# A change to a kernel

A Trainium2 kernel in raw Bass. Each change is traced through the code before it is run; then its result is given, and at the end why.

## The inputs

From the reference program:

~~~python
D_MODEL = 1024
BATCH = 1
SEQ = 256
DEPTH = 2
CHUNK = 64
D_HEAD = 64
QBLOCK = 128
ROPE_THETA = 10000.0
EPS = 1e-6
A_HEADS = 4
A_DV = 2 * D_HEAD
B_HEADS = 8
B_LOOKBACK = 8
B_BAND = (B_LOOKBACK + 1) * CHUNK
B_MAX_REL = 256
B_REL_SIZE = CHUNK + B_MAX_REL
C_HEADS = 4
C_DV = 2 * D_HEAD
N_BRANCH = 3
D_FF = 2816
A_QK = A_HEADS * 2 * D_HEAD
A_V = A_HEADS * A_DV
B_QKV = B_HEADS * D_HEAD
C_QK = C_HEADS * D_HEAD
C_V = C_HEADS * C_DV
SPLITS = (A_QK, A_QK, A_V, B_QKV, B_QKV, B_QKV, C_QK, C_QK, C_V, C_V, N_BRANCH * D_MODEL)
IN_COLS = sum(SPLITS)
DEPTH_2 = 1
GRID_W = 64
CTX_LEN = 256
D_MIX = D_MODEL
F_WIDTH = D_MIX // 4
N_FGROUPS = 4
FGROUP_DIM = F_WIDTH // N_FGROUPS
SSD_WIDTH = D_MIX - F_WIDTH
SSD_HEAD_DIM = 64
SSD_HEADS = SSD_WIDTH // SSD_HEAD_DIM
SSD_GROUPS = 4
HEADS_PER_GROUP = SSD_HEADS // SSD_GROUPS
D_STATE = 128
BC_WIDTH = SSD_GROUPS * D_STATE
CONV_DIM = SSD_WIDTH + 2 * BC_WIDTH
D_CONV = 7
CHUNK_2 = 128
XBC_OFF = F_WIDTH + SSD_WIDTH
def setup_inputs(seed=0):
    out = dict(first_inputs(seed))
    for name, value in second_inputs(seed + 1).items():
        if name != "x":
            out[name + "_2"] = value
    return out
def setup_inputs(seed=0):
    import zlib
    import numpy as np
    out = dict(_drawn_inputs(seed))
    spreads = {}
    factors = {'ffn1_norm': 3.332,
     'a_q_norm': 4.504,
     'a_k_norm': 4.52,
     'a_lambda_q1': 4.159,
     'a_subln': 4.328,
     'b_q_norm': 8.0,
     'b_k_norm': 8.0,
     'c_out_norm': 16.975,
     'ffn2_norm': 4.953,
     'b_ada_2': 13.679,
     'g_post_mix_2': 23.712,
     'g_post_ffn_2': 23.832,
     'conv_b_2': 46.529,
     'd_skip_2': 46.222,
     'g_ssd_2': 23.336,
     'a_lambda_q2': 3.685,
     'b_rel_bias': 3.731,
     'ctx_2': 8.0,
     'c_ctx_2': 7.156,
     'g_pre_mix_2': 7.481,
     'g_pre_ffn_2': 6.224,
     'a_log_2': 3.793}
    for name, (base, spread) in spreads.items():
        noise = np.random.default_rng([zlib.crc32(name.encode()), seed]).standard_normal(out[name].shape)
        drawn = base * np.exp(spread * noise) if base else spread * noise
        out[name] = __import__('jax').numpy.asarray(drawn.astype(out[name].dtype))
    for name, factor in factors.items():
        out[name] = (out[name] * factor).astype(out[name].dtype)
    return out
~~~

## The kernel

This version passes the check below. Parts that the changes do not touch are left out, as marked.

~~~python
import math
from contextlib import ExitStack
import numpy as np
import concourse.bass as bass
from concourse import mybir
F32 = mybir.dt.float32
F32R = mybir.dt.float32r
ALU = mybir.AluOpType
ACT = mybir.ActivationFunctionType
AX = mybir.AxisListType
P = 128
D = 1024
KT = D // P
S = 256
ST = S // P
DEPTH = 2
DFF = 2816
FC = DFF // P
FI = FC // 2
HD = 64
# ... lines 21 to 26 stand in the diff
GATE0 = PROJ0 + 2 * NGRP
NGATE = 12
BR0 = GATE0 + NGATE
WOUT0 = BR0 + 6
# ... lines 31 to 38 left out
NS = 5
# ... lines 40 to 55 left out
    after = {}
# ... lines 57 to 79 left out
        self.eng, self.sem, self.n = eng, sem, 0
# ... lines 81 to 100 left out
ROW = 64
NH = 12
NG = 4
XC = 6
NCONV = 14
AH, BH, CH = 4, 8, 4
LOWEST = -43.0
ACT_SET = "natural_log_exp_and_others"
NEG = -1.0e30
RB = 258
def build_program(nc, t):
# ... lines 112 to 124 left out
    raw = sb("raw", [P, NS, SLAB])
    wlo = at("wlo", [P, NS, SLAB], F32R, ring0)
    whi = sb("whi", [P, NS, SLAB], F32R)
    xT = sb("xT", [P, KT, S])
    gains_all = sb("gains_all", [P, 3 * DEPTH * KT])
# ... lines 130 to 132 left out
    ident = sb("ident", [P, P])
    ones = sb("ones", [P, P])
    cvec = sb("cvec", [P, 2 * KT])
# ... lines 136 to 170 left out
    sq = at("sq", [P, KT, S], F32, t0)
# ... lines 172 to 183 left out
    h1hi = sb("h1hi", [P, KT, S], F32R)
# ... lines 185 to 189 left out
    rope_cos = sb("rope_cos", [P, ST, HD])
    rope_sin = sb("rope_sin", [P, ST, HD])
    cosg = sb("cosg", [P, ST, 2, HD])
    sing = sb("sing", [P, ST, 2, HD])
    decay = sb("decay", [P, CH, S])
# ... lines 195 to 268 left out
    ps = ctx.enter_context(nc.psum_tensor("ps", [P, 8, 512], F32))
    ps_flat = ps[:, :, :].rearrange("p b n -> p (b n)")
    def sem(name):
        return ctx.enter_context(nc.semaphore(name))
    landed = [sem(f"slab_landed{s}") for s in range(NS)]
    hi_done = [sem(f"slab_hi_done{s}") for s in range(NS)]
# ... lines 275 to 285 stand in the diff
    out_stored = sem("out_stored")
    gx_ready, h_hi_ready, h_lo_ready, sq_ready = (sem(n) for n in ("gx_ready", "h_hi_ready", "h_lo_ready", "sq_ready"))
    ssum_done, var_ready, rsq_ready, r_ready = (sem(n) for n in ("ssum_done", "var_ready", "rsq_ready", "r_ready"))
    gate_scaled, gate_evac, sig_ready, hid_ready, hid_hi_ready, hid_lo_ready = (
        sem(n) for n in ("gate_scaled", "gate_evac", "sig_ready", "hid_ready", "hid_hi_ready", "hid_lo_ready"))
    acc_done = sem("acc_done")
    x_final = sem("x_final")
    proj_evac = sem("proj_evac")
    att_full = sem("att_full")
    att_free = sem("att_free")
# ... lines 296 to 306 stand in the diff
    act_step = sem("act_step")
    tables_landed, ctx_landed = sem("tables_landed"), sem("ctx_landed")
    c_low, c_sig, c_ready = sem("c_low"), sem("c_sig"), sem("c_ready")
    mods_evac, mods_summed, rows_evac = sem("mods_evac"), sem("mods_summed"), sem("rows_evac")
    csq_ready, csum_done, cvar_ready, crsq_ready, crs_ready, cnorm_ready, cmod_ready = (
        sem(n) for n in ("csq_ready", "csum_done", "cvar_ready", "crsq_ready", "crs_ready", "cnorm_ready", "cmod_ready"))
    hc_hi_ready, hc_lo_ready = sem("hc_hi_ready"), sem("hc_lo_ready")
    cpre_evac, cconv_low, cconv_sig, cconv_silu = (sem(n) for n in ("cpre_evac", "cconv_low", "cconv_sig", "cconv_silu"))
    ctok_done, ctok_ready = sem("ctok_done"), sem("ctok_ready")
    cdt_done, csums_done, h0_ready = (
        sem(n) for n in ("cdt_done", "csums_done", "h0_ready"))
# ... lines 318 to 323 left out
        sem(n) for n in ("base_ready", "conv_ready", "conv_low", "conv_sig", "conv_silu"))
# ... lines 325 to 332 left out
        sem(n) for n in ("cb_done", "seg_ready", "yoff_done", "yoff_ready", "y_done"))
# ... lines 334 to 338 left out
    def slab_used(eng, g):
        eng.wait_ge(used[PLACE[g] % NS], PLACE[g] // NS + 1)
    def ada_used(eng, a):
        eng.wait_ge(used[ADA_PLACE[a] % NS], ADA_PLACE[a] // NS + 1)
# ... lines 343 to 347 left out
    def vec2(name):
        a, b = PC[name]
        return pc[:, a:b]
# ... lines 351 to 359 stand in the diff
                slot, n = i % NS, i // NS
                if n > 0:
                    sp.wait_ge(used[slot], n)
                sp.dma_start(raw[:, slot, :], t["w"][i]).then_inc(landed[slot], 16)
                loaded[0] += 1
# ... lines 365 to 370 stand in the diff
                if pos == PROJ0 + 2:
                    at_least(sp, br_evac, 6 * l)
                    sp.dma_start(relbias[:, :, :], t["relbias"][l]).then_inc(bias_landed, 16)
                if l == 0 and pos == FFN20 + 8:
                    for dst, src in ((ctxT, "ctx"), (pc, "pc")):
                        sp.dma_start(dst.ap(), t[src]).then_inc(ctx_landed, 16)
                if l == DEPTH - 1 and pos == FFN20 + 8:
                    sp.wait_ge(m_ready, 2 * DEPTH)
                    for dst, src in ((dft_tok, "dft_tok"), (dft_chan, "dft_chan"), (tri, "tri")):
                        sp.dma_start(dst.ap(), t[src]).then_inc(tables_landed, 16)
                load(first + pos)
        for pos in range(BLOCK2_SLABS):
            load(BLOCK2_0 + pos)
        for j in range(4):
            sp.wait_ge(x_final, j + 1)
            sp.dma_start(t["out"][:, 2 * j:2 * j + 2, :], xT[:, 2 * j:2 * j + 2, :]).then_inc(out_stored, 16)
        sp.wait_ge(out_stored, 64)
    @block.gpsimd
    def _(pool):
        step = Steps(pool, pool_step)
        def cut_lo(g):
            slot = PLACE[g] % NS
            pool.wait_ge(hi_done[slot], SPLITS[g])
            for c in (slice(0, SLAB // 2), slice(SLAB // 2, SLAB)):
                ins = pool.tensor_tensor(wlo[:, slot, c], raw[:, slot, c], whi[:, slot, c].bitcast(F32), ALU.subtract)
            ins.then_inc(lo_done[slot], 1)
# ... lines 397 to 400 left out
        for n in range(NF3):
            for j in range(1, 4):
                pool.wait_ge(sq_ready, 4 * n + j + 1)
                ins = pool.tensor_tensor(sq[:, 0:2, :], sq[:, 0:2, :], sq[:, 2 * j:2 * j + 2, :], ALU.add)
                if j < 3:
                    step.done(ins)
            ins.then_inc(sq_added, 1)
            if n == 2:
                pool.wait_ge(ctx_landed, 32)
                for k in range(4):
                    v = ctxT[:, 2 * k:2 * k + 2, :]
                    ins = pool.tensor_tensor(csq[:, 2 * k:2 * k + 2, :], v, v, ALU.mult)
                step.done(ins)
                for k in range(1, 4):
                    ins = pool.tensor_tensor(csq[:, 0:2, :], csq[:, 0:2, :], csq[:, 2 * k:2 * k + 2, :], ALU.add)
# ... lines 416 to 423 left out
        for j in range(4):
            pool.wait_ge(hc_hi_ready, j + 1)
            c = slice(2 * j, 2 * j + 2)
            pool.tensor_tensor(hlo[:, c, :], ctxT[:, c, :], hhi[:, c, :].bitcast(F32), ALU.subtract).then_inc(hc_lo_ready, 1)
        cut_lo(CTX0)
        cut_lo(CTX0 + 1)
        for j in range(N_CTX):
# ... lines 431 to 433 left out
            for h in range(2):
                c = 2 * j + h
                if 1 <= c <= 10:
                    cols = slice(h * S, (h + 1) * S)
                    dst = cxs_t[:, c - 1, :] if c <= XC else cb_t[:, c - 1 - XC, :]
                    ins = pool.tensor_tensor(dst, cpost[:, j % 2, cols], ccex[:, j % 2, cols], ALU.mult)
# ... lines 440 to 451 left out
        for p in range(5, WOUT20):
            for j in (2 * (p - 5), 2 * (p - 5) + 1):
                pool.wait_ge(conv_sig, j + 1)
                dst = xs_t[:, j, :] if j < XC else b_t[:, j - XC, :] if j < 10 else c_t[:, j - 10, :]
                pool.tensor_tensor(dst, pre[:, j % 3, :], cex[:, j % 3, :], ALU.mult).then_inc(conv_silu, 1)
# ... lines 457 to 482 left out
        for pos in range(FFN30, FFN30 + 2):
            cut_lo(b2 + pos)
    @block.scalar
    def _(act):
        step = Steps(act, act_step)
        def cut_hi(g):
            if N_SLABS <= g < CTX0:
                return
# ... lines 491 to 501 stand in the diff
            act.activation(sq[:, 2 * j:2 * j + 2, :], xT[:, 2 * j:2 * j + 2, :], ACT.Square)\
               .then_inc(sq_ready, 1)
        def sigmoid(v):
            step.done(act.activation(v, v, ACT.Exp, scale=-1.0))
            step.done(act.activation(v, v, ACT.Ln, bias=1.0))
            return act.activation(v, v, ACT.Exp, scale=-1.0)
        def ada_evacuate(a, bank):
            ada_used(act, a)
            at_least(act, mods_summed, a)
            act.activation(ada_rows[:, :], ps[:, bank, 0:256], ACT.Copy).then_inc(rows_evac, 1)
        def token_rsqrt(n, width):
            act.wait_ge(var_ready, n + 1)
            step.done(act.activation(rsq0[:, 0:width], var[:, 0:width], ACT.Ln))
            act.activation(rsq0[:, 0:width], rsq0[:, 0:width], ACT.Exp, scale=-0.5).then_inc(rsq_ready, 1)
        def softplus_exp(v):
            act.wait_ge(dt_abs, v + 1)
            act.activation(du[v], dabs[v], ACT.Exp, scale=-1.0).then_inc(dt_exp, 1)
# ... lines 519 to 521 left out
        def ffn(g0, f):
# ... lines 523 to 525 left out
            def hidden_hi(i):
# ... lines 527 to 529 left out
                act.activation(hid_hi[i % 2][:, :, :], t_hid[:, :], ACT.Copy).then_inc(hid_hi_ready, 1)
            def ctx_half(j):
                return slice(S if j == 0 else 0, S if j == N_CTX - 1 else 2 * S)
            def ctx_conv(i):
# ... lines 534 to 537 left out
                if j is not None:
# ... lines 539 to 543 left out
                    act.activation(cpre[:, j % 2, cols], ps[:, bank, cols], ACT.Copy).then_inc(cpre_evac, 1)
# ... lines 545 to 557 left out
            def ctx_tokens(i):
# ... lines 559 to 563 left out
                for h in range(2):
                    c = 2 * j + h
                    if 1 <= c <= 10:
                        q = c - 1 if c <= XC else c - 1 - XC
                        dst = (cxs_tok if c <= XC else cb_tok)[:, :, q * P:(q + 1) * P]
                        ins = act.activation(dst, ps[:, bank, h * S:(h + 1) * S].rearrange("p (t n) -> p t n", n=P), ACT.Copy)
# ... lines 570 to 573 left out
            if f == 3:
                act.wait_ge(cmod_ready, 1)
                slab_used(act, g0 - 1)
                for j in range(4):
                    c = slice(2 * j, 2 * j + 2)
                    act.activation(hhi[:, c, :], ctxT[:, c, :], ACT.Copy).then_inc(hc_hi_ready, 1)
            cut_hi(g0 + 5)
            for i in range(1, FI):
# ... lines 582 to 584 left out
                if f == 2 and i == 1:
                    act.wait_ge(cvar_ready, 1)
                    step.done(act.activation(crsq[:, :], cvar[:, :], ACT.Ln))
                    act.activation(crsq[:, :], crsq[:, :], ACT.Exp, scale=-0.5).then_inc(crsq_ready, 1)
# ... lines 589 to 591 left out
                if f == 3:
                    ctx_tokens(i)
                hidden_hi(i)
# ... lines 595 to 611 stand in the diff
            if l > 0:
                for j in range(4):
                    split_piece(n, j)
# ... lines 615 to 622 left out
            for j in range(4):
                split_piece(n + 1, j)
# ... lines 625 to 633 left out
            def group(g):
                slab_used(act, m + 2 * g + 1)
                for tt in range(ST):
                    ins = act.activation(group_out[g](tt), ps[:, 2 * (g % 2) + tt, :], ACT.Identity,
                                         scale=rscale[:, S + tt:S + tt + 1])
                ins.then_inc(proj_evac, 1)
            def head_squares(qk, dst, g):
                act.wait_ge(proj_evac, NGRP * l + g)
                act.activation(dst, qk[:, :, :, :].rearrange("p t c n -> p (t c n)"), ACT.Square).then_inc(head_sq, 1)
            def small_rsqrt(k, width):
                act.wait_ge(stats_ready, 4 * l + k + 1)
                step.done(act.activation(small[:, 32:32 + width], small[:, 0:width], ACT.Ln))
                act.activation(small[:, 32:32 + width], small[:, 32:32 + width], ACT.Exp,
                               scale=-0.5).then_inc(stats_rsq, 1)
            def evacuate(stage, dst, banks, first=2048):
                act.wait_ge(att_full, l * NATT + stage + 1)
                act.activation(dst, ps_flat[:, first:first + banks], ACT.Copy).then_inc(att_free, 1)
            def exps(k, score):
                act.wait_ge(max_ready, 4 * l + k + 1)
# ... lines 653 to 656 left out
                ins.then_inc(exps_ready, 1)
# ... lines 658 to 728 left out
            act.activation(yT_hi[:, 0:8, :], ps_flat[:, 2048:4096], ACT.Copy).then_inc(yT_hi_ready, 1)
# ... lines 730 to 737 left out
            act.activation(yT_hi[:, 8:12, :], ps_flat[:, 2048:3072], ACT.Copy).then_inc(yT_hi_ready, 1)
            cut_hi(m + 36)
            cut_hi(m + 37)
            for half in range(2):
                act.wait_ge(m_ready, 2 * l + half + 1)
                act.activation(m_hi[:, 4 * half:4 * half + 4, :], merged[:, 4 * half:4 * half + 4, :],
                               ACT.Copy).then_inc(m_hi_ready, 1)
# ... lines 745 to 757 left out
        def rsqrt2(k):
            act.wait_ge(var2_ready, k + 1)
            step.done(act.activation(rsqa[:, :], var2[:, :], ACT.Ln))
            act.activation(rsqa[:, :], rsqa[:, :], ACT.Exp, scale=-0.5).then_inc(rsq2_ready, 1)
        cut_hi(b2 + 2)
        for j in range(4):
            act.wait_ge(x_ready, 4 * NF3 - 3 + j)
            act.activation(sq[:, 2 * j:2 * j + 2, :], xT[:, 2 * j:2 * j + 2, :], ACT.Square).then_inc(sq2_ready, 1)
# ... lines 766 to 775 left out
        for d in range(2):
            src = ps[:, 4 + 2 * d:6 + 2 * d, :].rearrange("p b (g n) -> p (b g) n", n=S)[:, :, 0:192]
# ... lines 778 to 793 left out
        def tokens(q):
            act.wait_ge(tok_done, q + 1)
            dst = xs_tok[:, :, 2 * q * P:(2 * q + 2) * P] if q < 3 else b_tok[:, :, 2 * (q - 3) * P:(2 * q - 4) * P]
            act.activation(dst.rearrange("p t (c n) -> p c t n", n=P), ps[:, 6, :].rearrange("p (c t n) -> p c t n", t=ST, n=P),
                           ACT.Copy).then_inc(tok_ready, 1)
# ... lines 799 to 805 left out
        for c, (kind, j) in enumerate(ORDER):
            if c == 6:
                act.wait_ge(dft1_done, 1)
                act.activation(w1[:, :, :], ps_flat[:, 2048:3072], ACT.Copy).then_inc(w1_ready, 1)
# ... lines 810 to 816 left out
            if kind == "dt":
                wait_chunk(act, c)
                act.activation(dtT[0:24, :], ps[0:24, c % 4, 0:S], ACT.Copy).then_inc(dtT_ready, 1)
# ... lines 820 to 827 left out
            else:
                wait_chunk(act, c)
                dst = u_t[:, j, :] if j < 2 else z_t[:, j - 2, :]
                act.activation(dst, ps[:, c % 4, 0:S], ACT.Copy).then_inc(uz_evac, 1)
            if c == 7:
                act.wait_ge(dft2_done, 1)
                act.activation(u_t[:, :, :], ps[:, 6, :], ACT.Copy).then_inc(dft_ready, 1)
# ... lines 835 to 843 left out
        act.activation(hhi[:, 0:2, :], u_t[:, :, :], ACT.Copy).then_inc(ycat_hi_ready, 1)
        for j in range(XC // 2):
            act.wait_ge(y_gated, j + 1)
            act.activation(sq[:, 2 * j:2 * j + 2, :], z_t[:, 2 * j:2 * j + 2, :], ACT.Square).then_inc(sq2_ready, 1)
        rsqrt2(1)
        for j in range(1, 4):
            act.wait_ge(y_normed, j)
            act.activation(hhi[:, 2 * j:2 * j + 2, :], z_t[:, 2 * j - 2:2 * j, :], ACT.Copy).then_inc(ycat_hi_ready, 1)
        cut_hi(b2 + WOUT20 + 4)
        cut_hi(b2 + WOUT20 + 5)
        for j in range(4):
            slab_used(act, b2 + WOUT20 + j)
            act.activation(sq[:, 2 * j:2 * j + 2, :], ps[:, 4 + j, :], ACT.Square).then_inc(sq2_ready, 1)
        rsqrt2(2)
        cut_hi(b2 + FFN30 + 2)
        for j in range(4):
            act.wait_ge(x_mixed, 1 + j)
            act.activation(sq[:, 2 * j:2 * j + 2, :], xT[:, 2 * j:2 * j + 2, :], ACT.Square).then_inc(sq2_ready, 1)
# ... lines 862 to 868 left out
        for j in range(4):
# ... lines 870 to 873 left out
            act.activation(sq[:, 2 * j:2 * j + 2, :], ps[:, j, :], ACT.Square).then_inc(sq2_ready, 1)
        rsqrt2(4)
    @block.tensor
    def _(pe):
        def weights(g):
            slot = PLACE[g] % NS
            pe.wait_ge(lo_done[slot], SPLITS[g])
            return slot
        def ada(a, bank):
            slot = ADA_PLACE[a] % NS
            pe.wait_ge(landed[slot], 16 * (ADA_PLACE[a] // NS + 1))
            if a == 0:
                pe.wait_ge(c_ready, 1)
            for j in range(2):
                for kk in range(4):
                    k = 4 * j + kk
                    ins = pe.matmul(ps[32 * kk:32 * kk + 32, bank, 0:256], c_pad[:, k, :], raw[:, slot, k * 256:(k + 1) * 256],
                                    start=(j == 0), stop=(j == 1), tile_position=(0, 32 * kk))
            ins.then_inc(used[slot], 1)
# ... lines 893 to 899 left out
        def settle(bank):
            cols = ones[:, :].rearrange("p (m s n) -> p m s n", m=2, s=2)
# ... lines 902 to 907 left out
        def block3(out, slot, b, hi, lo, start, stop, skip=False):
            w_hi, w_lo = (w[:, slot, b * P:(b + 1) * P] for w in (whi, wlo))
            pe.matmul(out, w_hi, hi, start=start, stop=False, skip_group_check=skip)
            pe.matmul(out, w_lo, hi, start=False, stop=False, skip_group_check=skip)
            return pe.matmul(out, w_hi, lo, start=False, stop=stop, skip_group_check=skip)
# ... lines 913 to 919 stand in the diff
            if token_major:
                for tt in range(ST):
                    for k in range(2):
                        ins = pe.matmul(ps[:, bank, S + tt:S + tt + 1], sq[:, k, tt * P:(tt + 1) * P],
                                        ones[:, 0:1], start=(k == 0), stop=(k == 1))
            ins.then_inc(ssum_done, 1)
        def ffn(g0, f, n, h_hi, h_lo):
            def chunk(g, bank):
                slot = weights(g)
                for c in range(2):
                    for k in range(KT):
                        ins = block3(ps[:, bank, c * S:(c + 1) * S], slot, c * KT + k, h_hi[:, k, :],
                                     h_lo[:, k, :], start=(k == 0), stop=(k == KT - 1))
                ins.then_inc(used[slot], 1)
            def down(i):
                slot = weights(g0 + down_at(i))
                pe.wait_ge(hid_lo_ready, f * FI + i + 1)
                hi, lo = hid_hi[i % 2], hid_lo[i % 2]
                for k in range(2):
                    for m in range(KT):
                        ins = block3(ps[:, m // 2, (m % 2) * S:(m % 2 + 1) * S], slot, k * KT + m,
                                     hi[:, k, :], lo[:, k, :],
                                     start=(i == 0 and k == 0 and m % 2 == 0), stop=False, skip=True)
                ins.then_inc(used[slot], 1)
            def ctx_first(i):
                bank = 6 - 2 * (i % 2)
                j = ctx_of(f, i)
                if j is not None:
                    if j == 0:
                        pe.wait_ge(hc_lo_ready, 4)
                    slot = weights(CTX0 + j)
                    for c in range(1 if j == N_CTX - 1 else 2):
                        for k in range(KT):
                            ins = block3(ps[:, bank, c * S:(c + 1) * S], slot, c * KT + k, hhi[:, k, :], hlo[:, k, :],
                                         start=(k == 0), stop=(k == KT - 1))
                    ins.then_inc(used[slot], 1)
                if i == 8:
                    pe.wait_ge(dA_ready, 1)
                    pe.wait_ge(tables_landed, 16 * 3)
                    f_, b_ = slice(0, 12), slice(12, 24)
                    sums = (((GT, dAc[0][:, f_]), (ones[:, :], dAc[1][:, f_])), ((LT, dAc[0][:, b_]),),
                            ((GT, dAc[1][:, f_]),), ((LT, dAc[1][:, b_]), (ones[:, :], dAc[0][:, b_])))
                    for q, terms in enumerate(sums):
                        for t_, (lhs, rhs) in enumerate(terms):
                            ins = pe.matmul(ps[:, bank, 12 * q:12 * q + 12], lhs, rhs, start=(t_ == 0), stop=(t_ == len(terms) - 1))
                    ins.then_inc(csums_done, 1)
            def ctx_second(i):
                bank = 6 - 2 * (i % 2)
                if i == 3:
                    pe.wait_ge(cpre_evac, 2)
                    for tt in range(ST):
                        ins = pe.transpose(ps[:, bank, 24 * tt:24 * tt + 24], cpre[0:24, 0, tt * P:(tt + 1) * P],
                                           ident[0:24, 0:24])
                    settle(bank).then_inc(cdt_done, 1)
                j = i - 5
                if 0 <= j < N_CTX:
# ... lines 976 to 979 left out
                    for h in range(2):
                        c = 2 * j + h
                        if 1 <= c <= 10:
                            src = cxs_t[:, c - 1, :] if c <= XC else cb_t[:, c - 1 - XC, :]
                            for tt in range(ST):
                                ins = pe.transpose(ps[:, bank, h * S + tt * P:h * S + (tt + 1) * P],
                                                   src[:, tt * P:(tt + 1) * P], ident[:, :])
                    ins.then_inc(ctok_done, 1)
            def ctx_evacuated(i):
                if ctx_of(f, i) is not None:
                    pe.wait_ge(cpre_evac, i - 1)
                if i == 3:
                    pe.wait_ge(dt_abs, 1)
                if 5 <= i < 5 + N_CTX:
# ... lines 994 to 1000 stand in the diff
                    for c in range(2):
                        for k in (2 * j, 2 * j + 1):
                            ins = block3(ps[:, 4 + half, c * S:(c + 1) * S], slot, c * KT + k, h_hi[:, k, :], h_lo[:, k, :],
                                         start=(c == 0 and k == 0), stop=(k == KT - 1), skip=True)
                    if j == 3:
                        ins.then_inc(used[slot], 1)
            if f == 2:
                pe.wait_ge(csq_ready, 1)
                for k in range(2):
                    ins = pe.matmul(ps[:, 7, S:2 * S], ones[:, :], csq[:, k, :], start=(k == 0), stop=(k == 1))
# ... lines 1011 to 1054 left out
            ins.then_inc(used[slot], 1)
        for l in range(DEPTH):
# ... lines 1057 to 1059 left out
            def group(g):
                if g >= 2:
                    pe.wait_ge(proj_evac, NGRP * l + g - 1)
                for half in range(2):
                    slot = weights(m + PROJ0 + 2 * g + half)
                    for kk in range(4):
                        k = 4 * half + kk
                        if g == 0 and kk % 2 == 0:
                            pe.wait_ge(h_lo_ready, 4 * (n + 1) + k // 2 + 1)
                        w_hi, w_lo = (w[:, slot, kk * 512:(kk + 1) * 512] for w in (whi, wlo))
                        for tt in range(ST):
                            out = ps[:, 2 * (g % 2) + tt, :]
                            h_hi, h_lo = (h[:, k, tt * P:(tt + 1) * P] for h in (h1hi, h1lo))
# ... lines 1073 to 1075 left out
                    ins.then_inc(used[slot], 1)
# ... lines 1077 to 1093 left out
            def gate_slab(k, settled=False):
# ... lines 1095 to 1106 left out
                ins.then_inc(used[slot], 1)
# ... lines 1108 to 1120 left out
            if l == 0:
                pe.wait_ge(const_landed, 64)
# ... lines 1123 to 1137 left out
            pe.wait_ge(w_ready, l + 1)
# ... lines 1139 to 1157 left out
            pe.wait_ge(exps_ready, 4 * l + 3)
# ... lines 1159 to 1167 left out
            pe.wait_ge(exps_ready, 4 * l + 4)
# ... lines 1169 to 1202 left out
            for q in range(6):
# ... lines 1204 to 1221 left out
                ins.then_inc(used[slot], 1)
            def wout(q, half):
                slot = weights(m + WOUT0 + q) if half == 0 else PLACE[m + WOUT0 + q] % NS
                pe.wait_ge(m_lo_ready, 2 * l + half + 1)
# ... lines 1226 to 1229 left out
                if half == 1:
                    ins.then_inc(used[slot], 1)
# ... lines 1232 to 1240 left out
        def sums2(k, count, bank, src, waits):
# ... lines 1242 to 1247 left out
        pe.wait_ge(x_ready, 4 * NF3 - 3)
# ... lines 1249 to 1261 left out
        def projected(c, ins):
            if c % 2 == 0 and c < 22:
                ins.then_inc(proj2_done, 1)
            else:
                ins.then_inc(used[PLACE[b2 + c // 2] % NS], 1)
        for j in range(4):
            pe.wait_ge(hx_lo_ready, j + 1)
            if j == 0:
                pe.wait_ge(var2_ready, 1)
                pe.wait_ge(x_ready, 4 * NF3)
# ... lines 1272 to 1298 left out
        def tokens(q):
# ... lines 1300 to 1303 left out
            for c in range(2):
                j = 2 * q + c
                src = xs_t[:, j, :] if j < XC else b_t[:, j - XC, :]
# ... lines 1307 to 1397 left out
        def wout(q, first, last):
# ... lines 1399 to 1405 left out
            if last == KT:
                ins.then_inc(used[slot], 1)
# ... lines 1408 to 1420 left out
    def _(dve):
        step = Steps(dve, dve_step)
        done = step.done
        def tt_(out, a, b, op):
            return dve.tensor_tensor(out, a, b, op)
# ... lines 1426 to 1429 left out
        def cut_lo(g):
            if N_SLABS <= g < CTX0:
                return
            slot = PLACE[g] % NS
            dve.wait_ge(hi_done[slot], SPLITS[g])
            tt_(wlo[:, slot, :], raw[:, slot, :], whi[:, slot, :].bitcast(F32), ALU.subtract).then_inc(lo_done[slot], 1)
# ... lines 1436 to 1448 left out
        def low(n, j):
            dve.wait_ge(h_hi_ready, 4 * n + j + 1)
            for k in (2 * j, 2 * j + 1):
                ins = dve.scalar_tensor_tensor(h1lo[:, k, :], xT[:, k, :], gains_all[:, n * KT + k:n * KT + k + 1],
                                               h1hi[:, k, :].bitcast(F32), ALU.mult, ALU.subtract)
            ins.then_inc(h_lo_ready, 1)
        def split(n, update):
            update(0)
            update(1)
            low(n, 0)
            update(2)
            low(n, 1)
            update(3)
            low(n, 2)
            low(n, 3)
        def add_ffn(g0, f):
            def update(j):
# ... lines 1466 to 1469 left out
                x2 = xT[:, 2 * j:2 * j + 2, :].rearrange("p a b -> p (a b)")
                dve.scalar_tensor_tensor(x2, ps[:, j, :], 0.5, x2, ALU.mult, ALU.add).then_inc(x_ready, 1)
            return update
        b_ada = vec2("b_ada").unsqueeze(2).to_broadcast([P, 6 * KT, 2])
        conv_w = vec2("conv_w").rearrange("p (c k) -> p c k", k=TAPS)
        conv_b = vec2("conv_b")
        mid = TAPS // 2
        def modulation(first, last):
            m = slice(first, last)
            dve.wait_ge(ctx_landed, 32)
            dve.wait_ge(mods_evac, last // 2)
            done(tt_(mods[:, m, :], mods_raw[:, m, :], b_ada[:, m, :], ALU.add))
        def dt_value(v, src):
            t24 = "p (t n) -> p t n"
            done(tt_(dv[v].rearrange(t24, n=24), src.rearrange(t24, n=24), vec2("dt_bias").unsqueeze(1).to_broadcast([P, 2, 24]),
                     ALU.add))
# ... lines 1486 to 1503 left out
        def ctx_conv(j, h):
            c = 2 * j + h
            if 1 <= c <= 10:
                q = c - 1
                cols = slice(h * S, (h + 1) * S)
                dve.wait_ge(cpre_evac, j + 1)
                at_least(dve, cconv_silu, j - 1)
                src, dst = cpre[:, j % 2, cols], cpost[:, j % 2, cols]
                done(dve.tensor_scalar(dst, src, conv_w[:, q, mid:mid + 1], conv_b[:, q:q + 1], ALU.mult, ALU.add))
                for d in (-3, -2, -1, 1, 2, 3):
                    lo, hi = max(0, -d), S - max(0, d)
                    done(dve.scalar_tensor_tensor(dst[:, lo:hi], src[:, lo + d:hi + d], conv_w[:, q, mid + d:mid + d + 1],
                                                  dst[:, lo:hi], ALU.mult, ALU.add))
# ... lines 1517 to 1519 left out
        def ffn(g0, f):
# ... lines 1521 to 1536 left out
            def hidden_lo(i):
                dve.wait_ge(hid_hi_ready, f * FI + i + 1)
                tt_(hid_lo[i % 2][:, :, :].rearrange("p a b -> p (a b)"), t_hid[:, :],
                    hid_hi[i % 2][:, :, :].rearrange("p a b -> p (a b)").bitcast(F32),
                    ALU.subtract).then_inc(hid_lo_ready, 1)
# ... lines 1542 to 1545 left out
            for i in range(1, FI):
# ... lines 1547 to 1578 left out
                if f == 3 and i == 5:
                    dt_final(0)
                if f == 3 and i == 8:
                    dve.wait_ge(tail_ready, 1)
                    tt_(wc, tail_c, dt_[0], ALU.mult).then_inc(wx_ready, 1)
                if f == 3 and i == 9:
                    dve.wait_ge(tables_landed, 16 * 3)
                    dve.tensor_copy(ident_r[:, :], ident[:, :])
                    dve.tensor_scalar(mask_r[:, :, :], tri[:, 2:4, :], -2.0 ** 100, None, ALU.mult).then_inc(masks_ready, 1)
                    modulation(2 * KT, 6 * KT)
                    done(dve.tensor_scalar(affn, mods[:, 4 * KT:5 * KT, 0], 1.0, None, ALU.add))
# ... lines 1590 to 1601 stand in the diff
            if l > 0:
                split(n, add_ffn(m - FFN_SLABS, 2 * l - 1))
            cut_lo(m + 2)
# ... lines 1605 to 1609 left out
            if l == 0:
                dve.wait_ge(c_sig, 1)
                done(dve.memset(c_pad[:, :, :], 0.0))
                tt_(c_pad[:, :, 0:2], csilu[:, :].rearrange("p (k v) -> p k v", v=2),
                    cvec[:, :].rearrange("p (k v) -> p k v", v=2), ALU.mult)
                dve.wait_ge(const_landed, 64)
                done(tt_(sel[:, :], ident[:, 0:32], ident[:, 32:64], ALU.add))
                done(tt_(sel[:, :], sel[:, :], ident[:, 64:96], ALU.add))
                tt_(sel[:, :], sel[:, :], ident[:, 96:128], ALU.add).then_inc(c_ready, 1)
# ... lines 1619 to 1627 left out
            dve.wait_ge(const_landed, 64)
# ... lines 1629 to 1693 left out
            def score_max(k, stage, score, keys, bias):
                dve.wait_ge(att_full, l * NATT + stage + 1)
                src = ps_flat[:, 2048:2048 + 8 * keys].rearrange("p (m n) -> p m n", m=8)
# ... lines 1697 to 1703 left out
                dve.tensor_reduce(small[:, 128 + 8 * k:136 + 8 * k], score, AX.X, ALU.max,
                                  negate=True).then_inc(max_ready, 1)
# ... lines 1706 to 1709 left out
            rope(qkC, 1, 4, lambda c: rope_cos[:, 1, :], lambda c: rope_sin[:, 1, :]).then_inc(qk_ready, 1)
# ... lines 1711 to 1715 left out
            dve.wait_ge(exps_ready, 4 * l + 2)
# ... lines 1717 to 1731 left out
            ins.then_inc(w_ready, 1)
# ... lines 1733 to 1761 left out
            dve.wait_ge(exps_ready, 4 * l + 4)
# ... lines 1763 to 1804 left out
            def transposed_lo(j, a, b):
                dve.wait_ge(yT_hi_ready, 2 * l + j + 1)
# ... lines 1807 to 1816 left out
            for q in range(6):
                branch, half = q // 2, q % 2
# ... lines 1819 to 1836 left out
                if q >= 4:
                    dve.wait_ge(m_hi_ready, 2 * l + half + 1)
# ... lines 1839 to 1844 left out
            def add_mixer(j):
                slab_used(dve, wout0 + j)
                x2 = xT[:, 2 * j:2 * j + 2, :].rearrange("p a b -> p (a b)")
                tt_(x2, x2, ps[:, (j + 2) % 4, :], ALU.add).then_inc(x_ready, 1)
# ... lines 1849 to 1876 left out
        def x_scaled(j, gain, signal):
            for c in range(2):
                k = 2 * j + c
                dve.scalar_tensor_tensor(gx[:, j % 2, c * S:(c + 1) * S], xT[:, k, :], gain[:, k:k + 1], r2[:, :],
                                         ALU.mult, ALU.mult).then_inc(signal, 1)
        def hx_low(j, first, count, signal):
# ... lines 1883 to 1887 left out
            ins.then_inc(signal, 1)
        def modulated(gain, first, n, scaled, signal):
            x_scaled(0, gain, scaled)
            x_scaled(1, gain, scaled)
            for j in range(4):
                hx_low(j, first, KT * n, signal)
                if j < 2:
                    dve.wait_ge(signal, (4 * NF3 if n else 0) + j + 1)
# ... lines 1896 to 1899 left out
        def conv(j):
            dve.wait_ge(base_ready, j + 1)
            src, dst = (v.rearrange("p (r n) -> p r n", n=ROW)
# ... lines 1903 to 1945 left out
        for d in range(2):
            h1 = hstate[:, d, 1, :].rearrange("p (g n) -> p g n", n=192)
            src = ps[:, 4 + 2 * d:6 + 2 * d, :].rearrange("p b (g n) -> p (b g) n", n=S)[:, :, 0:192]
# ... lines 1949 to 1971 left out
        def ycat_low(j, src):
            dve.wait_ge(ycat_hi_ready, j + 1)
            tt_(hlo[:, 2 * j:2 * j + 2, :], src, hhi[:, 2 * j:2 * j + 2, :].bitcast(F32), ALU.subtract).then_inc(ycat_lo_ready, 1)
# ... lines 1975 to 1994 left out
        def gated_add(banks, gate, signal):
            for j in range(4):
# ... lines 1997 to 2001 left out
                tt_(x2, x2, gated[:, 2 * j:2 * j + 2, :], ALU.add).then_inc(signal, 1)
# ... lines 2003 to 2056 left out
def lay_out(a):
# ... lines 2058 to 2094 left out
    scale = 1.0 / math.sqrt(S * 64)
# ... lines 2096 to 2123 left out
~~~

## The check

Each version is built for the chip and then run in the instruction-level simulator with its race detector on. The run must end, and the outputs must be finite and agree with the reference within bounds. A version can fail by a data race, a semaphore race, a deadlock, NaN or inf, wrong values, a read of memory that it has not written, or a refusal by the build. The simulator fills memory that was never written with NaN and refuses most reads of bytes that still belong to an earlier tile.

## Change 1, to the kernel above

~~~diff
--- before.py
+++ after.py
@@ -21,6 +21,7 @@
 EPS = 1e-6
 BLK = 16
 SLAB = BLK * P
+PART = SLAB // 2
 FFN_SLABS = 3 * FI
 NGRP = 9
 PROJ0 = FFN_SLABS
@@ -275,11 +276,11 @@
     lo_done = [sem(f"slab_lo_done{s}") for s in range(NS)]
     used = [sem(f"slab_used{s}") for s in range(NS)]
     const_landed = sem("const_landed")
-    ones_landed = sem("ones_landed")
-    cvec_landed = sem("cvec_landed")
+    first_landed = sem("first_landed")
     sq_added = sem("sq_added")
     x_landed, gains_landed = [sem(f"x_landed{j}") for j in range(4)], sem("gains_landed")
     x_ready = sem("x_ready")
+    part_landed, part_hi, part_lo = sem("part_landed"), sem("part_hi"), sem("part_lo")
     head_sq, pool_step = sem("head_sq"), sem("pool_step")
     pv_landed = sem("pv_landed")
     bias_landed = sem("bias_landed")
@@ -296,11 +297,11 @@
     gsig_scaled, gsig_done = sem("gsig_scaled"), sem("gsig_done")
     stats_ready, stats_rsq = sem("stats_ready"), sem("stats_rsq")
     qk_ready = sem("qk_ready")
-    max_ready, exps_ready, w_ready, pT_ready = (sem(n) for n in ("max_ready", "exps_ready", "w_ready", "pT_ready"))
+    max_ready, exps_ready, w_ready = (sem(n) for n in ("max_ready", "exps_ready", "w_ready"))
     lam_ready, lam_exp = sem("lam_ready"), sem("lam_exp")
     cg_low, cg_sig = sem("cg_low"), sem("cg_sig")
     y_ready = sem("y_ready")
-    yT_hi_ready, yT_lo_ready = sem("yT_hi_ready"), sem("yT_lo_ready")
+    yT_hi_ready = sem("yT_hi_ready")
     br_evac = sem("br_evac")
     m_ready, m_hi_ready, m_lo_ready = sem("m_ready"), sem("m_hi_ready"), sem("m_lo_ready")
     dve_step = sem("dve_step")
@@ -351,9 +352,20 @@
     @block.sync
     def _(sp):
         sp.dma_start(gains_all[:, :], t["gains"]).then_inc(gains_landed, 16)
-        for j in range(4):
+        def load_x(j):
             sp.dma_start(xT[:, 2 * j:2 * j + 2, :], t["x"][:, 2 * j:2 * j + 2, :]).then_inc(x_landed[j], 16)
-        loaded = [0]
+        def load_part(g, c, signal):
+            sp.dma_start(raw[:, g, c * PART:(c + 1) * PART], t["w"][g][:, c * PART:(c + 1) * PART]).then_inc(signal, 16)
+        load_x(0)
+        load_part(0, 0, part_landed)
+        for j in range(1, 4):
+            load_x(j)
+        load_part(0, 1, landed[0])
+        load_part(1, 0, part_landed)
+        load_part(1, 1, landed[1])
+        sp.dma_start(ones[:, :], t["ones"]).then_inc(first_landed, 16)
+        sp.dma_start(cvec[:, :], t["cvec"]).then_inc(first_landed, 16)
+        loaded = [2]
         def load(g):
             while loaded[0] <= PLACE[g]:
                 i = loaded[0]
@@ -365,6 +377,9 @@
         for l in range(DEPTH):
             first = l * LAYER_SLABS
             for pos in range(LAYER_SLABS):
+                if l == 0 and pos == 4:
+                    for dst, src in ((ident, "ident"), (rope_cos, "rope_cos"), (rope_sin, "rope_sin"), (decay, "decay")):
+                        sp.dma_start(dst.ap(), t[src]).then_inc(const_landed, 16)
                 if pos == PROJ0 - 6:
                     at_least(sp, y_ready, 3 * l)
                     sp.dma_start(pv[:, :], t["pv"][l]).then_inc(pv_landed, 16)
@@ -491,11 +506,19 @@
             slot = PLACE[g] % NS
             act.wait_ge(landed[slot], 16 * (PLACE[g] // NS + 1))
             act.activation(whi[:, slot, :], raw[:, slot, :], ACT.Copy).then_inc(hi_done[slot], 1)
+        def first_hi(j):
+            act.wait_ge(x_landed[j], 16)
+            for k in (2 * j, 2 * j + 1):
+                ins = act.activation(h1hi[:, k, :], xT[:, k, :], ACT.Identity, scale=gains_all[:, k:k + 1])
+            ins.then_inc(h_hi_ready, 1)
+        def first_part(g):
+            act.wait_ge(part_landed, 16 * (g + 1))
+            act.activation(whi[:, g, 0:PART], raw[:, g, 0:PART], ACT.Copy).then_inc(part_hi, 1)
+        def second_part(g):
+            act.wait_ge(landed[g], 16)
+            act.activation(whi[:, g, PART:SLAB], raw[:, g, PART:SLAB], ACT.Copy).then_inc(hi_done[g], 1)
         def split_piece(n, j):
-            if n == 0:
-                act.wait_ge(x_landed[j], 16)
-            else:
-                act.wait_ge(x_ready, 4 * (n - 1) + j + 1)
+            act.wait_ge(x_ready, 4 * (n - 1) + j + 1)
             for k in (2 * j, 2 * j + 1):
                 ins = act.activation(h1hi[:, k, :], xT[:, k, :], ACT.Identity, scale=gains_all[:, n * KT + k:n * KT + k + 1])
             ins.then_inc(h_hi_ready, 1)
@@ -595,17 +618,17 @@
                 cut_hi(g0 + 3 * i + 4)
                 if i < FI - 1:
                     cut_hi(g0 + 3 * i + 5)
+        act.preload_act_table_set(ACT_SET)
         act.wait_ge(gains_landed, 16)
-        act.dma_start(cvec[:, :], t["cvec"]).then_inc(cvec_landed, 16)
-        act.dma_start(ones[:, :], t["ones"]).then_inc(ones_landed, 16)
-        for dst, src in ((ident, "ident"), (rope_cos, "rope_cos"),
-                         (rope_sin, "rope_sin"), (decay, "decay")):
-            act.dma_start(dst.ap(), t[src]).then_inc(const_landed, 16)
-        act.preload_act_table_set(ACT_SET)
+        first_hi(0)
+        first_part(0)
+        for j in range(1, 4):
+            first_hi(j)
+        second_part(0)
+        first_part(1)
+        second_part(1)
         for j in range(4):
-            split_piece(0, j)
-        cut_hi(0)
-        cut_hi(1)
+            act.activation(sq[:, 2 * j:2 * j + 2, :], xT[:, 2 * j:2 * j + 2, :], ACT.Square).then_inc(sq_ready, 1)
         for l in range(DEPTH):
             m = l * LAYER_SLABS
             n = 3 * l
@@ -913,7 +936,7 @@
         def token_sums(n, token_major):
             bank = 6 if token_major else 7
             if n == 0:
-                pe.wait_ge(ones_landed, 16)
+                pe.wait_ge(first_landed, 32)
             pe.wait_ge(sq_added, n + 1)
             for k in range(2):
                 ins = pe.matmul(ps[:, bank, 0:S], ones[:, :], sq[:, k, :], start=(k == 0), stop=(k == 1))
@@ -994,7 +1017,19 @@
                     pe.wait_ge(ctok_ready, i - 4)
             at_least(pe, gate_evac, f * FI)
             at_least(pe, hid_ready, f * FI)
-            for j in range(4):
+            for half in range(2 if f == 0 else 0):
+                for c in range(2):
+                    if c == 0:
+                        pe.wait_ge(part_lo, half + 1)
+                    else:
+                        weights(half)
+                    for k in range(KT):
+                        if half == 0 and c == 0 and k % 2 == 0:
+                            pe.wait_ge(h_lo_ready, k // 2 + 1)
+                        ins = block3(ps[:, 4 + half, c * S:(c + 1) * S], half, c * KT + k, h_hi[:, k, :], h_lo[:, k, :],
+                                     start=(k == 0), stop=(k == KT - 1))
+                ins.then_inc(used[half], 1)
+            for j in range(4 if f > 0 else 0):
                 pe.wait_ge(h_lo_ready, 4 * n + j + 1)
                 for half in range(2):
                     slot = weights(g0 + half) if j == 0 else PLACE[g0 + half] % NS
@@ -1590,12 +1625,23 @@
                     tt_(affn, affn, vec2("g_pre_ffn"), ALU.mult)
                     tt_(gmix, mods[:, 2 * KT:3 * KT, 0], vec2("g_post_mix"), ALU.mult)
                     done(tt_(gffn, mods[:, 5 * KT:6 * KT, 0], vec2("g_post_ffn"), ALU.mult))
-        dve.wait_ge(cvec_landed, 16)
+        def first_part(g):
+            dve.wait_ge(part_hi, g + 1)
+            c = slice(0, PART)
+            tt_(wlo[:, g, c], raw[:, g, c], whi[:, g, c].bitcast(F32), ALU.subtract).then_inc(part_lo, 1)
+        def second_part(g):
+            dve.wait_ge(hi_done[g], 1)
+            c = slice(PART, SLAB)
+            tt_(wlo[:, g, c], raw[:, g, c], whi[:, g, c].bitcast(F32), ALU.subtract).then_inc(lo_done[g], 1)
+        low(0, 0)
+        first_part(0)
+        for j in range(1, 4):
+            low(0, j)
+        second_part(0)
+        first_part(1)
+        second_part(1)
+        dve.wait_ge(first_landed, 32)
         dve.tensor_scalar(csilu[:, :], cvec[:, :], LOWEST, None, ALU.max).then_inc(c_low, 1)
-        for j in range(4):
-            low(0, j)
-        cut_lo(0)
-        cut_lo(1)
         for l in range(DEPTH):
             m = l * LAYER_SLABS
             n = 3 * l
~~~

### Trace

1. The hunks, in order.
- `PART = SLAB // 2` is added.
- Semaphores: `ones_landed` and `cvec_landed` become `first_landed`. `part_landed`, `part_hi` and `part_lo` are new. `pT_ready` and `yT_lo_ready` go.
- Sync queue: slabs 0 and 1 load in halves between the x loads, then `ones` and `cvec`; `loaded = [2]`. The four constant tables move to `pos == 4`.
- Scalar engine: `first_hi`, `first_part`, `second_part`; the `n == 0` arm of `split_piece` goes; the squares come last.
- Tensor engine: the token sums wait on `first_landed`; the first up-projection for `f == 0` goes by column half, the old loop stays for `f > 0`.
- Vector engine: the low parts come in the same piecewise order, and `csilu` comes after them.

2. Sizes. `SLAB` is 16 * 128 = 2048, so `PART` is 1024. `block3` reads columns `b * P` with `b = c * KT + k`. For c = 0, b runs 0..7, columns 0..1023; for c = 1, b runs 8..15, columns 1024..2047. Half c of a slab is exactly what half c of the matmuls needs.

3. Can the split slabs sit in other slots than the loader assumes? `load_part` writes `raw[:, g, ...]` for g = 0, 1, and `loaded = [2]` resumes at place 2. This needs `PLACE[0] == 0` and `PLACE[1] == 1`; the lines that build `PLACE` are left out, so it stays unconfirmed. Nothing printed contradicts it.

4. The second halves. `load_part(0, 1, landed[0])` and `load_part(1, 1, landed[1])` each have their own semaphore. `second_part` waits `act.wait_ge(landed[g], 16)`. The next load of slot 0 waits `used[0]` at 1 and brings `landed[0]` to 32, which is what `16 * (PLACE[g] // NS + 1)` expects. No other DMA can supply the first 16, so these waits are sound.

5. The first halves. The sync queue issues `load_part(0, 0, part_landed)`, then `load_x(1)` to `load_x(3)`, then `load_part(0, 1, landed[0])`, then `load_part(1, 0, part_landed)`. No wait stands between any of them. The scalar engine runs `act.wait_ge(part_landed, 16 * (g + 1))`, which is 16 for g = 0 and 32 for g = 1.

6. Which increments can bring `part_landed` to 16? Each of the two DMAs adds 16. The Trainium skill, on DMA, states that the 16 is made of one increment from each participating DMA engine as its own share lands, and that two DMAs in flight on one semaphore let the earlier count be filled by the later one's early engines. It also states that completion is not FIFO per issuing engine. Both transfers span 128 partitions. A possible state is slab 0's half with 13 engines finished and slab 1's with 3: the count is 16 and three engines' partitions of `raw[:, 0, 0:1024]` have not landed.

7. Does another wait hold slab 1's first half back until the scalar engine has passed its wait for 16? The second transfer is issued from SP with no `wait_ge` before it in the whole stretch. The scalar engine's earlier waits are `gains_landed` at 16 and `x_landed[0]` at 16; neither concerns slab 0's half. Nothing orders the second DMA's increments after the wait for 16. The suspicion stands: different increments can meet that wait, and the activation behind it reads `raw[:, 0, 0:PART]`.

8. The other merged counts. `first_landed` also gathers two DMAs, `ones` and `cvec`, but both waiters ask for 32, the whole total, so no mixture can pass early. `const_landed` is still waited at 64 for four tables. `x_landed[j]` stays one semaphore per piece. Only `part_landed` is waited at a partial total with both DMAs in flight.

9. Scalar and vector ordering. Scalar: `first_hi(0)`, `first_part(0)`, `first_hi(1..3)`, `second_part(0)`, `first_part(1)`, `second_part(1)`, squares. Vector: `low(0, 0)` waits `h_hi_ready` 1, `first_part(0)` waits `part_hi` 1, `low(0, 1..3)` waits 2..4, `second_part(0)` waits `hi_done[0]` 1, then slab 1 with `part_hi` 2 and `hi_done[1]` 1. The scalar engine waits only for DMAs here, so there is no cycle. The vector read of `xT` and `gains_all` is covered through `h_hi_ready`, raised after the scalar engine's waits on both.

10. Squares. The new loop raises `sq_ready` four times after the x waits inside `first_hi` on the same engine. The count by the end of n = 0 is 4, as the pool's `4 * n + j + 1` expects.

11. Tensor engine, first trips. half 0, c 0: waits `part_lo` 1, then `h_lo_ready` 1, 2, 3, 4 at k = 0, 2, 4, 6. c 1: `weights(0)` waits `lo_done[0]`. half 1: `part_lo` 2, then `lo_done[1]`. `used[half]` rises once each. Does `start=(k == 0)` at c = 1 spoil c = 0? The Trainium skill's PSUM page says the flag clears only the written bits over the bank, not data. The c = 0 sum has already finished at k = 7, so it keeps its value. Banks 4 and 5 are separate.

12. The moved constant loads. At `pos == 4` four slabs have been requested, and the tables follow in queue order. A loader wait for slot 0 before that point would need `used[0]`, which step 11 reaches without `ident` or the rope tables. `c_ready` waits `const_landed` 64 later on the vector engine. Where the first `ada` call falls is left out, so no cycle can be shown. The removed names `pT_ready` and `yT_lo_ready` have no use in the printed lines.

13. Weighing. The arithmetic, the accumulation order and the engine order hold. The fault is the wait for 16 on `part_landed`, which two unordered DMAs feed. That exists in the program on every schedule, before any matmul, and a race detector is built to report it; stale or unlanded bytes in `raw` would be only its possible effect. The forecast is a semaphore race on `part_landed`.

Verdict before the run: it fails with a semaphore race (chance of passing: 10 in 100).

### Result

The version failed with a semaphore race.

~~~text
SemaphoreRace: Activation (I-996) waits for semaphore $129 part_landed >= 16, which can be met by SP (I-171) (incremented it to 16) and also by SP (I-176) (incremented it to 32): on hardware the wait may pass after either.
~~~

## Trying a fix

Steps 5 to 7 found this fault. SP (I-171) is slab 0's first half and SP (I-176) slab 1's; both feed `part_landed`, and the Activation wait for 16 is `first_part(0)`. A repair has to give each half its own count, as `landed[g]` already does for the second halves.

~~~diff
--- before.py
+++ after.py
@@ -281,5 +281,5 @@
     x_landed, gains_landed = [sem(f"x_landed{j}") for j in range(4)], sem("gains_landed")
     x_ready = sem("x_ready")
-    part_landed, part_hi, part_lo = sem("part_landed"), sem("part_hi"), sem("part_lo")
+    part_landed, part_hi, part_lo = [sem(f"part_landed{g}") for g in range(2)], sem("part_hi"), sem("part_lo")
     head_sq, pool_step = sem("head_sq"), sem("pool_step")
     pv_landed = sem("pv_landed")
@@ -358,9 +358,9 @@
             sp.dma_start(raw[:, g, c * PART:(c + 1) * PART], t["w"][g][:, c * PART:(c + 1) * PART]).then_inc(signal, 16)
         load_x(0)
-        load_part(0, 0, part_landed)
+        load_part(0, 0, part_landed[0])
         for j in range(1, 4):
             load_x(j)
         load_part(0, 1, landed[0])
-        load_part(1, 0, part_landed)
+        load_part(1, 0, part_landed[1])
         load_part(1, 1, landed[1])
         sp.dma_start(ones[:, :], t["ones"]).then_inc(first_landed, 16)
@@ -513,5 +513,5 @@
             ins.then_inc(h_hi_ready, 1)
         def first_part(g):
-            act.wait_ge(part_landed, 16 * (g + 1))
+            act.wait_ge(part_landed[g], 16)
             act.activation(whi[:, g, 0:PART], raw[:, g, 0:PART], ACT.Copy).then_inc(part_hi, 1)
         def second_part(g):
~~~

Each `part_landed[g]` is raised by one DMA only, so its wait for 16 means that whole half has landed. The queue order, the split loads and the later counts stay as they were. One more semaphore is used. What remains is a fault hidden behind the first one, such as the moved table loads against a left-out wait, or a left-out use of a removed name. Chance of passing: 83 in 100.

The patched version passed the check.

The pass confirms that `part_landed[0]` and `part_landed[1]`, each fed by one DMA and waited at its full 16, remove the race; the patched version was not run on a chip. This is a cure: none of the four half loads waits for another, as the change intended, and the price is one more semaphore. A count of its own for each half is not the only repair, as the text before the run had it: a wait for 32 in `first_part(0)`, or a wait that holds slab 1's first half back, would remove this race too, with more ordering than the program needs. The left-out uses that the forecast feared gave no failure in this check.

## Why change 1 failed

The deciding rule is on the Trainium skill's DMA page: a DMA's increments come from engines that finish independently, and only the full count means its data landed. Where a wait counts a DMA's increments, an increment that it did not count is safe only when ordered after the wait or after the counted increments; here it was ordered after neither. Before the change each slab was one DMA on its slot's `landed`, and a slot's next load waited for `used`.

A chip is exposed too: the page reports stale partitions on trn2 from two in-flight DMAs sharing a semaphore. No run shown here gives stale data in this kernel.

The trace in hindsight. The forecast was right, for the right cause, and steps 5 to 7 decided it. The sum 13 + 3 = 16 holds, and step 8 rightly cleared `first_landed`, whose two printed waits ask for 32. Step 1 is wrong on the queue order: only slab 0's first half stands between the x loads, and the other three halves follow `load_x(3)`; step 5 has the order right, so nothing rests on it. Step 3 rested on the left-out lines that build `PLACE`, and step 12's "four slabs have been requested" rests on them too. The patched version passes with the slots, the table position and the matmul order unchanged, so none of these brought a failure that the check reports. The trace named no second fault, and none showed.

To carry over. When a change splits a load into several DMAs on one semaphore, check each wait below the total. It is safe if something holds the later DMA until that wait has passed, or until the DMAs that the wait counts have landed. Otherwise give each DMA its own semaphore, or wait for the total.
